# A change to a kernel

A Trainium2 kernel in raw Bass. Each change is traced through the code before it is run; then its result is given, and at the end why.

## The inputs

From the reference program:

~~~python
D_MODEL = 1024
BATCH = 1
SEQ = 512
DEPTH = 2
N_MIXERS = 2
N_CONV_LAYERS = (DEPTH + 1) // 2
N_SGU_LAYERS = DEPTH // 2
CONV_WIDTH = 3
SGU_WIDTH = 2 * D_MODEL
SGU_HEADS = 8
SGU_HEAD_DIM = SGU_WIDTH // SGU_HEADS
CHUNK = 128
N_EXPERTS = 16
N_GROUPS = 4
EXPERTS_PER_GROUP = N_EXPERTS // N_GROUPS
TOP_K = 2
EXPERT_FF = D_MODEL // 2
DEEPNORM_ALPHA = (2 * DEPTH) ** 0.25
DEEPNORM_BETA = (8 * DEPTH) ** -0.25
LN_EPS = 1e-5
kernel_name = 'hybrid_conv_sgu_grouped_moe_deepnorm'
_drawn_inputs = setup_inputs
def setup_inputs(seed: int = 0) -> dict:
    key = jax.random.key(seed)
    ks = jax.random.split(key, 20)
    f32 = jnp.float32
    D, E, F = D_MODEL, N_EXPERTS, EXPERT_FF
    nrm = lambda k, shape, scale: jax.random.normal(k, shape, f32) * scale
    return {
        'x': nrm(ks[0], (BATCH, SEQ, D), 1.0),
        'a_w_in': nrm(ks[1], (N_CONV_LAYERS, D, 3 * D), D ** -0.5),
        'a_conv_w': nrm(ks[2], (N_CONV_LAYERS, CONV_WIDTH, D), CONV_WIDTH ** -0.5),
        'a_w_out': nrm(ks[3], (N_CONV_LAYERS, D, D), D ** -0.5 * DEEPNORM_BETA),
        'b_w_in': nrm(ks[4], (N_SGU_LAYERS, D, 2 * SGU_WIDTH), D ** -0.5),
        'b_ln_g': 1.0 + nrm(ks[5], (N_SGU_LAYERS, SGU_WIDTH), 0.02),
        'b_ln_b': nrm(ks[6], (N_SGU_LAYERS, SGU_WIDTH), 0.02),
        'b_ws': nrm(ks[7], (N_SGU_LAYERS, SGU_HEADS, CHUNK, CHUNK), CHUNK ** -0.5),
        'b_bs': 1.0 + nrm(ks[8], (N_SGU_LAYERS, SGU_HEADS, CHUNK), 0.1),
        'b_w_out': nrm(ks[9], (N_SGU_LAYERS, SGU_WIDTH, D), SGU_WIDTH ** -0.5 * DEEPNORM_BETA),
        'router_w': nrm(ks[10], (D, E), D ** -0.5),
        'router_bias': nrm(ks[11], (E,), 0.01),
        'moe_w_gate': nrm(ks[12], (DEPTH, E, D, F), D ** -0.5),
        'moe_w_up': nrm(ks[13], (DEPTH, E, D, F), D ** -0.5),
        'moe_w_down': nrm(ks[14], (DEPTH, E, F, D), F ** -0.5 * DEEPNORM_BETA),
        'ln_mix_g': 1.0 + nrm(ks[15], (DEPTH, D), 0.02),
        'ln_mix_b': nrm(ks[16], (DEPTH, D), 0.02),
        'ln_ffn_g': 1.0 + nrm(ks[17], (DEPTH, D), 0.02),
        'ln_ffn_b': nrm(ks[18], (DEPTH, D), 0.02),
    }
def setup_inputs(seed=0):
    import zlib
    import numpy as np
    out = dict(_drawn_inputs(seed))
    spreads = {}
    factors = {'b_ln_g': 3.956, 'b_ln_b': 5.588}
    for name, (base, spread) in spreads.items():
        noise = np.random.default_rng([zlib.crc32(name.encode()), seed]).standard_normal(out[name].shape)
        drawn = base * np.exp(spread * noise) if base else spread * noise
        out[name] = __import__('jax').numpy.asarray(drawn.astype(out[name].dtype))
    for name, factor in factors.items():
        out[name] = (out[name] * factor).astype(out[name].dtype)
    return out
~~~

## The kernel

This version passes the check below. Parts that the changes do not touch are left out, as marked.

~~~python
import concourse.bass as bass
from concourse import mybir
from contextlib import ExitStack
F32 = mybir.dt.float32
F32R = mybir.dt.float32r
BF16 = mybir.dt.bfloat16
I32 = mybir.dt.int32
ALU = mybir.AluOpType
ACT = mybir.ActivationFunctionType
AX = mybir.AxisListType
P = 128
D = 1024
S = 512
NT = S // P
KD = D // P
BANK = 512
E = 16
T = 112
# ... lines 19 to 21 left out
KF = F // P
# ... lines 23 to 27 left out
KB = 1024
UN = 1024
RING = 8
# ... lines 31 to 75 left out
class Chain:
    def __init__(self, eng, sem):
        self.eng, self.sem, self.n, self.i, self.per = eng, sem, 0, 0, 0
    def post(self, ins):
        ins.then_inc(self.sem, 1)
        self.n += 1
    def sync(self):
        self.eng.wait_ge(self.sem, self.n if isinstance(self.i, int) else self.i * self.per + self.n)
    def step(self, ins):
        self.post(ins)
# ... lines 86 to 95 left out
def hybrid_decoder(nc, x, x_t, w_dense0, w_moe, w_dense1, conv_w, router_w, router_bias,
                   w_s, b_s, v_gain, v_bias, ln_par, out):
    ctx = ExitStack()
    with ctx:
# ... lines 100 to 113 left out
        hi = place("hi", [P, RING, UN], F32R)
        lo = place("lo", [P, RING, UN], F32R)
# ... lines 116 to 140 left out
        xgT_hi = place("xgT_hi", [P, KD, P], F32R, 16 * KB)
        xgT_lo = place("xgT_lo", [P, KD, P], F32R, 20 * KB)
        sgate = place("sgate", [P, F], F32, 24 * KB)
        hid = place("hid", [P, F], F32, 26 * KB)
        hT_hi = place("hT_hi", [P, KF, P], F32R, 28 * KB)
        hT_lo = place("hT_lo", [P, KF, P], F32R, 30 * KB)
        y_last = [[[place(f"y_last{l}_{q}_{part}", [P, D], F32R, o * KB) for part, o in zip(("hi", "lo"), offs)]
# ... lines 148 to 150 left out
        hT_last = [place(f"hT_last_{part}", [P, KF, P], F32R, o) for part, o in (("hi", 16 * KB), ("lo", 20 * KB))]
# ... lines 152 to 237 left out
        ps = ctx.enter_context(nc.psum_tensor("ps", [P, 8, BANK], F32))
# ... lines 239 to 348 left out
        def split_hi(act, n, step=0, i=0):
# ... lines 350 to 356 left out
            nc.scalar.activation(hi[:, s, :], flat(raw_units(n)), ACT.Copy).then_inc(hi_ready, 1)
        def wait_raw(eng, n):
            eng.wait_ge(raw_in[raw_slot(n) // 2], PAIRS[n] * 16)
        def split_lo(eng, n, step=0, i=0):
            s = slot_of(n)
            eng.wait_ge(hi_ready, at(LO, n, step, i))
            eng.tensor_tensor(lo[:, s, :], flat(raw_units(n)), hi[:, s, :], ALU.subtract).then_inc(lo_ready, 1)
        def passes(out_, a_hi, a_lo, b_hi, b_lo, first, last):
            nc.tensor.matmul(out_, a_hi, b_hi, start=first, stop=False)
            nc.tensor.matmul(out_, a_hi, b_lo, start=False, stop=False)
            return nc.tensor.matmul(out_, a_lo, b_hi, start=False, stop=last)
# ... lines 368 to 390 left out
        def rows_by_slot(chain, layer, es=slice(0, E)):
# ... lines 392 to 439 left out
        def overflow_pool(pool, layer, spare):
            o, load = over[layer], heavy(pool, layer)
            chain = Chain(pool, o.pool)
            def expert(turn, e):
                q = e + E * (turn - 1)
                src = idx[0:T, e:e + 1] if isinstance(e, int) else idx[0:T, bass.ds(e, 1)]
                chain.post(nc.gpsimd.tensor_copy(idx_col[0:T, 0:1], src))
# ... lines 447 to 560 left out
        def overflow_pe(pe, layer, load, soon, sum_by_slot, sum_half):
            o = over[layer]
            def expert(turn, e):
# ... lines 564 to 570 left out
                for k in range(EP):
# ... lines 572 to 581 left out
                    for u in range(2):
                        r = 2 * k + u
                        for h in range(2):
                            cols = slice(u * UN + h * BANK, u * UN + (h + 1) * BANK)
                            if r < GU:
                                ins = nc.tensor.matmul(ps[0:T, h, :], x_over[:, r, 0:T], w_over[layer][:, k % 2, cols],
                                                       start=(r == 0), stop=(r == GU - 1))
                            else:
                                ins = nc.tensor.matmul(ps[0:T, 2 + h, :], h_over[:, r - GU, 0:T], w_over[layer][:, k % 2, cols],
# ... lines 591 to 650 left out
                    step = 0 if isinstance(i, int) else 2 * EU
                    for k in range(GU // 2):
                        load_pair(gu0(layer, e + 1) + 2 * k, expert_pair(e + 1, i, k), step, i)
                    for k in range(DN // 2):
                        load_pair(dn0(layer, e) + 2 * k, expert_pair(e, i, GU // 2 + k), step, i)
                for k in range(GU // 2):
                    load_pair(gu0(layer, 0) + 2 * k, w_moe[layer, 0, k, :, :])
                turn(0)
                turn(1)
                with sp.Fori(0, 6) as i:
                    turn(2, i)
                    turn(3, i)
                turn(14)
                for k in range(DN // 2):
                    load_pair(dn0(layer, E - 1) + 2 * k, w_moe[layer, E - 1, GU // 2 + k, :, :])
            def sums(layer):
                def load(k, t):
                    sp.dma_start(Y[layer][k][t][:, :], y_rows[layer][k * S + t * P:k * S + (t + 1) * P, :]) \
                      .then_inc(tile1_in[k] if t else (first_in, second_in)[k][0], 16)
                wait_rows_out(sp, layer)
                for t in range(2 - layer):
                    if t == 1:
                        wait_lo(sp, dn0(layer, E - 1) + DN - 1)
                    for k in range(2):
                        load(k, t)
            experts(0)
            load_pair(V0, w_dense1[NC // 2, :, :])
            sums(0)
            for k in range(1, 8):
                load_pair(V0 + 2 * k, w_dense1[NC // 2 + k, :, :])
            for k in range(NC // 2):
                load_pair(U0 + 2 * k, w_dense1[k, :, :])
            for k in range(8):
                load_pair(SO0 + 2 * k, w_dense1[NC + k, :, :])
            experts(1)
            sums(1)
        @block.gpsimd
        def _(pool):
            chain = Chain(pool, pool_step)
            spare = pool.alloc_register("spare")
            for t_, v_ in ((eps, EPS), (ones_b, 1.0), (ones_f, 1.0), (warm, 1.0)):
                chain.post(nc.gpsimd.memset(t_[:, :], v_))
            chain.step(nc.gpsimd.memset(ch[:, 0:2], 0.0))
            chain.post(nc.gpsimd.affine_select(out=ident[:, :], in_=ones_f[:, :], compare_op=ALU.is_equal, fill=0.0,
                                               base=0, pattern=[[-1, P]], channel_multiplier=1))
            chain.post(nc.gpsimd.affine_select(out=tri[:, :], in_=ones_b[:, :], compare_op=ALU.is_ge, fill=0.0,
                                               base=0, pattern=[[1, P]], channel_multiplier=-1))
            chain.post(nc.gpsimd.affine_select(out=earlier[:, :, :],
                                               in_=ones_f[:, 0:G * G].rearrange("p (i j) -> p i j", i=G),
                                               compare_op=ALU.is_gt, fill=0.0,
                                               base=0, pattern=[[1, G], [-1, G]], channel_multiplier=0))
            chain.step(nc.gpsimd.iota(iota_i[:, :], pattern=[[1, P]], base=1, channel_multiplier=0))
            chain.step(nc.gpsimd.tensor_copy(iota_s[:, :], iota_i[:, :]))
            chain.step(nc.gpsimd.iota(iota_i[:, 0:NT], pattern=[[P, NT]], base=0, channel_multiplier=0))
            chain.step(nc.gpsimd.tensor_copy(tok_par[:, :, :, 0], iota_i[:, 0:NT, None].to_broadcast([P, NT, E])))
            chain.step(nc.gpsimd.iota(iota_i[:, 0:NT], pattern=[[0, NT]], base=0, channel_multiplier=1))
            chain.post(nc.gpsimd.tensor_copy(tok_par[:, :, :, 1], iota_i[:, 0:NT, None].to_broadcast([P, NT, E])))
            chain.step(nc.gpsimd.memset(tok_par[:, :, :, 2], 1.0))
            chain.step(nc.gpsimd.iota(iota_i[:, 0:E], pattern=[[1, E]], base=0, channel_multiplier=0))
            chain.step(nc.gpsimd.tensor_copy(e_num[:, :], iota_i[:, 0:E]))
            chain.step(nc.gpsimd.iota(iota_i[:, 0:1], pattern=[[0, 1]], base=S, channel_multiplier=1))
            chain.post(nc.gpsimd.tensor_copy(no_row[:, 0:1], iota_i[:, 0:1]))
            chain.step(nc.gpsimd.iota(iota_i[:, 1:2], pattern=[[0, 1]], base=-S, channel_multiplier=-1))
            nc.gpsimd.tensor_copy(no_row[:, 1:2], iota_i[:, 1:2]).then_inc(consts, 1)
            nc.gpsimd.memset(X[:, 0, :], 0.0).then_inc(consts, 1)
            pool.wait_ge(ws_in, 16)
            nc.gpsimd.affine_select(out=bsb[:, :, :], in_=ws_sum[:, :, :], compare_op=ALU.is_ge, fill=0.0,
                                    base=0, pattern=[[0, H], [-1, P]], channel_multiplier=1).then_inc(ws_masked, 1)
            def fetch(layer, c, i=0):
                e, b, n = plus(c, i), c % 2, plus(c + E * layer, i)
                if c + E * layer >= 2:
                    pool.wait_ge(xgT_ready, n - 1)
                    if gathers(layer, c) > 1:
                        pool.wait_ge(xg_in[b], 16 * (gathers(layer, c) - 1))
                gather(pool, b, idx[0:T, e:e + 1]).then_inc(xg_in[b], 16)
            def add_out(layer, c, i=0):
                e, b, n = plus(c, i), c % 2, plus(c + STORED * layer, i)
                pool.wait_ge(y_copied, n + 1)
                pool.wait_ge(slot_gate_ready, layer + 1)
                scatter(pool, layer, y[0:T, b, :], odx[0:T, e:e + 1]).then_inc(y_out[b], 16)
# ... lines 731 to 736 stand in the diff
                    fetch(layer, e)
                pool.wait_ge(idx_ready, 2 * layer + 2)
                def turn(e, i=0):
                    if e + 3 < E:
                        fetch(layer, e + 3, i)
                    if e:
                        add_out(layer, e - 1, i)
                pool.wait_ge(zero_out, 16 * 4)
                for e in range(STORED + 1):
                    turn(e)
                wait_rows_out(pool, layer)
                for t in range(2 - layer, NT):
                    pool.dma_start(X[:, t, :], y_rows[layer][t * P:(t + 1) * P, :], accum_op=ALU.add) \
                        .then_inc(first_in[t], 16)
                for t in range(2 - layer, NT):
                    pool.wait_ge(first_in[t], 16 if t == 1 else 16 * (layer + 1))
                    pool.dma_start(X[:, t, :], y_rows[layer][S + t * P:S + (t + 1) * P, :], accum_op=ALU.add) \
                        .then_inc(second_in[t], 16)
                    if layer == 0 and t == 2:
                        wait_lo(pool, V0 + 1)
                        pool.wait_ge(tile1_in[0], 16)
                        chain.step(nc.gpsimd.tensor_tensor(X[:, 1, :], X[:, 1, :], Y[0][0][1][:, :], ALU.add))
                        pool.wait_ge(tile1_in[1], 16)
                        nc.gpsimd.tensor_tensor(X[:, 1, :], X[:, 1, :], Y[0][1][1][:, :], ALU.add).then_inc(tile1_added, 1)
            experts(0)
            overflow_pool(pool, 0, spare)
            wait_rows_out(pool, 0)
            pool.wait_ge(sum_taken, 1)
            pool.dma_start(bsb[:, :, :].rearrange("p h i -> p (h i)"), b_s.partition_broadcast(P)).then_inc(bs_in, 16)
            pool.wait_ge(g_ready, 14)
            pool.dma_start(rgb[1][:, :], ln_par[1, 0, :, :].rearrange("g (k p) -> (g k) p", p=P)).then_inc(rgb_in[1], 16)
            experts(1)
            overflow_pool(pool, 1, spare)
            for t in range(NT - 1):
                pool.wait_ge(scaled, t + 1)
                pool.wait_ge(par_in, 32 * 4)
                nc.gpsimd.tensor_tensor(X[:, t, :], X[:, t, :], ffn_par[1][:, 1, :], ALU.add).then_inc(normed_p, 1)
        @block.scalar
        def _(act):
            preloads = Chain(act, act_step)
            def copy(o, i_):
                return nc.scalar.activation(o, i_, ACT.Copy)
            def preload(func):
                preloads.step(nc.scalar.activation(warm[:, :], eps[:, :], func))
            for c in range(4):
                act.wait_ge(xt_in[c], 16)
                copy(xT_hi[:, 2 * c:2 * c + 2, :], xT_raw[:, 2 * c:2 * c + 2, :]).then_inc(xt_hi, 1)
                if c == 0:
                    split_hi(act, 0)
            for n in (1, 2):
                split_hi(act, n)
            for o, i_ in ((rw[:, :, :], router_w), (rbias[:, :], router_bias.partition_broadcast(P)),
                          (cw[:, :, :], conv_w), (vg[:, :], v_gain), (vb[:, :], v_bias)):
                act.dma_start(o, i_).then_inc(small_in, 16)
            act.dma_start(rgb[0][:, :], ln_par[0, 0, :, :].rearrange("g (k p) -> (g k) p", p=P)).then_inc(rgb_in[0], 16)
            for n in range(3, CRING):
                split_hi(act, n)
            act.dma_start(ws_sum[:, :, :], w_s).then_inc(ws_in, 16)
            act.wait_ge(consts, 2)
            for l in (0, 1):
                for k in range(2):
                    act.dma_start(y_rows[l][k * S:(k + 1) * S, :].rearrange("(t p) d -> p t d", p=P),
                                  X[:, 0:1, :].to_broadcast([P, NT, D])).then_inc(zero_out, 16)
            def spatial_weights(dst):
                copy(dst[:, :, :].rearrange("p h i -> p (h i)"),
                     ps[:, 6:8, :].rearrange("p b n -> p (b n)")).then_inc(ws_copied, 1)
            def conv_tile(c, i, ahead):
                j = plus(c, i)
                for n in ahead[:-1]:
                    split_hi(act, n, CRING, i)
                act.wait_ge(unit_used, plus(3 * c + 3, i, 6))
                if c:
                    act.wait_ge(bz_ready, j)
                copy(cgate[:, :], ps[:, 3 * (c % 2) + 1, :]).then_inc(c_ready, 1)
                split_hi(act, ahead[-1], CRING, i)
                act.wait_ge(bz_ready, j + 1)
                copy(tile_of(bz_hi, j), z[:, :]).then_inc(bz_hi_ready, 1)
            conv_tile(0, 0, (6, 7, 8))
            act.wait_ge(ws_tr, 1)
            spatial_weights(wcT)
# ... lines 817 to 850 left out
            def experts(layer):
                m0 = E * layer
                def x_hi(c, i=0):
                    act.wait_ge(xgT_ready, plus(c + m0 + 1, i))
                    copy(xgT_hi[:, :, 0:T], slots(ps[:, 5:7, :])).then_inc(xgT_hi_ready, 1)
# ... lines 856 to 863 left out
                def h_hi(c, i=0, dst=hT_hi):
# ... lines 865 to 891 left out
                def last_turns():
# ... lines 893 to 897 left out
                    h_hi(E - 1, dst=hT_last[0])
# ... lines 899 to 1030 left out
        def _(dve):
# ... lines 1032 to 1071 left out
            def router_weights(layer):
# ... lines 1073 to 1076 left out
                chain.post(nc.vector.tensor_copy(scr[layer]["c2"][:, :], r_sum[layer][:, 1, :]))
# ... lines 1078 to 1088 left out
            def half_moments(t, h):
                chain.post(nc.vector.bn_stats(stats[:, h, :], X[:, t, h * BANK:(h + 1) * BANK]))
            def moments(q, t):
                for h in range(2):
                    chain.post(nc.vector.bn_stats(stats[:, h, :], X[:, t, h * BANK:(h + 1) * BANK]))
# ... lines 1094 to 1098 left out
            def norm(q, t, par, n_par, last_step=True, src=None, parts=1):
# ... lines 1100 to 1110 left out
                for c in range(parts):
                    cols = slice(c * n, (c + 1) * n)
                    nc.vector.scalar_tensor_tensor(out=X[:, t, cols], in0=X[:, t, cols], scalar=rstd[:, t:t + 1],
                                                   in1=par[:, 1, cols], op0=ALU.mult, op1=ALU.add).then_inc(normed, 1)
            def mixed(layer, t):
                def take(cols, src, n):
                    nc.vector.scalar_tensor_tensor(out=X[:, t, cols], in0=X[:, t, cols], scalar=ALPHA, in1=src,
# ... lines 1118 to 1142 left out
            def route(layer, t):
# ... lines 1144 to 1152 left out
                chain.post(nc.vector.tensor_tensor(scr[layer]["beats"][:, :, :, 0, :], other, mine, ALU.is_gt))
# ... lines 1154 to 1163 left out
                chain.post(nc.vector.tensor_tensor(scr[layer]["gbeats"][:, :, 0, :], other, mine, ALU.is_gt))
# ... lines 1165 to 1230 left out
            def experts(layer):
                m0 = E * layer
                def x_lo(c, i=0):
                    dve.wait_ge(xgT_hi_ready, plus(c + m0 + 1, i))
                    nc.vector.tensor_tensor(xgT_lo[:, :, 0:T], slots(ps[:, 5:7, :]), xgT_hi[:, :, 0:T], ALU.subtract) \
# ... lines 1236 to 1243 left out
                def h_lo(c, i=0, parts=(hT_hi, hT_lo)):
# ... lines 1245 to 1260 left out
                def last_turns():
# ... lines 1262 to 1266 left out
                    h_lo(E - 1, parts=hT_last)
                    def y_lo(q, cols, src):
                        dve.wait_ge(yl_hi_ready, 3 * layer + q)
                        last = min(q - 1, 1)
                        nc.vector.scalar_tensor_tensor(out=y_last[layer][last][1][0:T, cols], in0=src,
                                                       scalar=slot_gate[0:T, E - 2 + last:E - 1 + last],
                                                       in1=y_last[layer][last][0][0:T, cols], op0=ALU.mult,
# ... lines 1274 to 1304 left out
            def combine(layer):
# ... lines 1306 to 1314 left out
                def first_tile():
                    for h in range(2):
                        cols = slice(h * BANK, (h + 1) * BANK)
                        dve.wait_ge(sum_ready, SUMS[0] * layer + h + 1)
                        ins = nc.vector.tensor_tensor(X[:, 0, cols], X[:, 0, cols], ps[:, SB[layer][0] + h, :], ALU.add)
# ... lines 1320 to 1324 left out
                        chain.post(nc.vector.bn_stats(stats[:, h, :], X[:, 0, cols]))
# ... lines 1326 to 1334 left out
                def moments_of_sum(t):
                    for h in range(2):
                        dve.wait_ge(sum_ready, SUMS[0] + 2 * t + h + 1)
                        chain.post(nc.vector.bn_stats(stats[:, h, :], ps[:, SB[1][t] + h, :]))
# ... lines 1339 to 1368 left out
            def v_part(half, t, b):
                nb = 2 * half + b
                dve.wait_ge(v_copied, 2 * NT * half + 2 * t + b + 1)
                chain.post(nc.vector.bn_stats(v_parts[:, t, nb, :], V[:, 4 * nb:4 * nb + 4, t, :]))
# ... lines 1373 to 1380 left out
            for t in range(NT):
                ins = nc.vector.bn_aggr(mv[:, t, :], v_parts[:, t, :, :].rearrange("p a b -> p (a b)"))
                if t < NT - 1:
                    chain.post(ins)
# ... lines 1385 to 1441 left out
        def _(pe):
            def conv_tile(c, i=0):
# ... lines 1444 to 1446 left out
                for g in range(3):
# ... lines 1448 to 1450 left out
                    for k in range(KD):
# ... lines 1452 to 1454 left out
                        ins = passes(ps[:, 3 * (c % 2) + g, :], hi[:, s, w], lo[:, s, w], xT_hi[:, k, :], xT_lo[:, k, :],
# ... lines 1456 to 1489 left out
            def mix(layer, t, between):
# ... lines 1491 to 1497 left out
                for m, (k, h, n) in enumerate(steps):
                    s = slot_of(n)
                    if layer == 0:
# ... lines 1501 to 1508 left out
                        cols, bank = slice(h * BANK, (h + 1) * BANK), (6, 0)[t % 2] + h
                        last_of_unit = h == 1
                        first, last = k == 0, k == KD - 1
                    else:
# ... lines 1513 to 1515 left out
                        cols, bank = slice((k % 2) * BANK, (k % 2 + 1) * BANK), 4 + t
                        last_of_unit = k % 2 == 1
                        first, last = k == 0, k == NC - 1
                    ins = passes(ps[:, bank, :], a_hi, a_lo, hi[:, s, cols], lo[:, s, cols], first, last)
# ... lines 1520 to 1550 left out
                dst = ps[:, LGB[layer], 160:160 + E]
                for u in range(t):
                    nc.tensor.matmul(dst, ones_b[:, :], sel[:, u, :], start=(u == 0), stop=False)
                nc.tensor.matmul(dst, tri[:, :], sel[:, t, :], start=(t == 0), stop=True).then_inc(pos_ready, 1)
            def first_rows(layer, t):
                pe.wait_ge(normed, NORMS * layer + t + 1)
                pe.wait_ge(hot0_ready, NT * layer + t + 1)
                for k in range(KD):
                    ins = nc.tensor.matmul(ps[:, 5 + k // 4, (k % 4) * P:(k % 4) * P + T], X[:, t, k * P:(k + 1) * P],
                                           scr[layer]["hot0"][:, t, :], start=(t == 0 and k % 4 == 0), stop=(t == NT - 1),
                                           skip_group_check=True)
                if t == NT - 1:
                    ins.then_inc(xgT_ready, 1)
            def first_ids(layer, t):
                pe.wait_ge(hot_ready, 2 * NT * layer + t + 1)
                ins = sum_by_slot(hot[layer][t], IDA[layer], t, 0, 3, range(NA))
                if t == NT - 1:
                    ins.then_inc(ids_ready, 1)
            def counts(layer):
                for u in range(NT):
                    ins = nc.tensor.matmul(ps[:, LGB[layer], 192:192 + E], ones_b[:, :], sel[:, u, :],
                                           start=(u == 0), stop=(u == NT - 1))
                ins.then_inc(cnt_ready, 1)
            def sum_by_slot(onehot, bank, t, first, n, es=range(E)):
                for e in es:
                    ins = nc.tensor.matmul(ps[:, bank, n * e:n * (e + 1)], onehot[:, e, :],
                                           tok_par[:, t, e, first:first + n],
                                           start=(t == 0 and e == es[0]), stop=(t == NT - 1), skip_group_check=True)
                return ins
            def gates_to_slots(layer, t):
                if t == 0:
                    pe.wait_ge(gates_done, layer + 1)
                pe.wait_ge(hot_ready, 2 * NT * layer + NT + t + 1)
                ins = sum_by_slot(hot[layer][t], 7, t, 0, 7)
                if t == NT - 1:
                    ins.then_inc(gates_by_slot, 1)
            def mix_and_route(layer):
                def T_(t):
                    def f():
                        if layer == 0 and t == NT - 1:
                            turn_tile(t, TRB[layer], first_wait=lambda h: pe.wait_ge(mix_taken, NT + h))
                            return
                        pe.wait_ge(mix_taken, (NT + 1) * layer + t + 1)
                        turn_tile(t, TRB[layer])
                    return f
                L = lambda t: lambda: logits(layer, t)
                C = lambda t: lambda: positions(layer, t)
                mix(layer, 0, {})
                mix(layer, 1, {0: (T_(0),), 1: (L(0),)})
                mix(layer, 2, {0: (C(0), T_(1)), 1: (L(1),)})
                mix(layer, 3, {0: (C(1), T_(2)), 1: (L(2),)})
                positions(layer, 2)
                T_(3)()
                first_rows(layer, 0)
                logits(layer, 3)
                first_rows(layer, 1)
                first_ids(layer, 0)
                first_ids(layer, 1)
                first_rows(layer, 2)
                first_ids(layer, 2)
                positions(layer, 3)
                first_rows(layer, 3)
                first_ids(layer, 3)
            def experts(layer):
                m0 = E * layer
                def turn_x(c, i=0):
                    pe.wait_ge(xg_in[c % 2], plus(16 * gathers(layer, c), i, 16))
                    if c + m0:
                        pe.wait_ge(xgT_lo_ready, plus(c + m0, i))
                    for k in range(KD):
                        ins = nc.tensor.transpose(ps[:, 5 + k // 4, (k % 4) * P:(k % 4) * P + T],
                                                  xg[0:T, c % 2, k * P:(k + 1) * P], ident[0:T, 0:T])
                    ins.then_inc(xgT_ready, 1)
                def gate_up(c, step=0, i=0, between=None):
                    pe.wait_ge(xgT_lo_ready, plus(c + m0 + 1, i))
                    if c + m0:
                        pe.wait_ge(hid_ready, plus(c + m0, i))
                    for k in range(GU):
                        n = gu0(layer, c) + k
                        s = slot_of(n)
# ... lines 1631 to 1637 stand in the diff
                            between(k)
                def turn_h(c, i=0):
                    pe.wait_ge(hid_ready, plus(c + m0 + 1, i))
                    if c + m0:
                        pe.wait_ge(hT_lo_ready, plus(c + m0, i))
                    for k in range(KF):
                        ins = nc.tensor.transpose(ps[:, 4, k * P:k * P + T], hid[0:T, k * P:(k + 1) * P],
                                                  ident[0:T, 0:T])
                    ins.then_inc(hT_ready, 1)
                def down(c, step=0, i=0, units=range(DN)):
                    pe.wait_ge(hT_lo_ready, plus(c + m0 + 1, i))
                    if c + m0:
                        pe.wait_ge(y_copied, plus(c + STORED * layer, i))
                    for k in units:
                        n = dn0(layer, c) + k
                        s = slot_of(n)
# ... lines 1654 to 1660 stand in the diff
                    pe.wait_ge(xgT_lo_ready, E * (layer + 1))
                    pe.wait_ge(slot_gate_ready, layer + 1)
                    pe.wait_ge(hT_lo_ready, E * (layer + 1))
                    for h in range(2):
                        cols = slice(h * BANK, (h + 1) * BANK)
                        for k in range(DN):
# ... lines 1667 to 1673 stand in the diff
                        if h == 0:
                            ins.then_inc(half_done, 1)
                def turned_hot():
                    pe.wait_ge(xg_in[1], 16 * gathers(layer, 1))
                    pe.wait_ge(idx_ready, 2 * layer + 1)
                    pe.wait_ge(most_ready, layer + 1)
                    for q in range(2):
                        for t in range(NT):
                            ins = nc.tensor.matmul(ps[0:T, 2 + q, t * P:(t + 1) * P], hot[layer][t][:, E - 2 + q, 0:T],
                                                   ident_b[layer][:, :], start=True, stop=True)
                    ins.then_inc(hotT_in, 1)
                def turn(e, i=0):
                    step = 0 if isinstance(i, int) else 2 * EU
                    gate_up(e + 1, step, i)
                    turn_x(e + 2, i)
                    down(e, step, i)
                    turn_h(e + 1, i)
                def gate_up_first():
                    pe.wait_ge(xgT_hi_ready, m0 + 1)
                    pe.wait_ge(xgT_lo_ready, m0 + 1)
                    def product(k, h):
                        n = gu0(layer, 0) + k
                        return nc.tensor.matmul(ps[0:T, h, :], x0[:, k, 0:T], flat(raw_units(n))[:, h * F:(h + 1) * F],
                                                start=(k == 0), stop=(k == GU - 1))
                    for k in range(GU - 2):
                        wait_raw(pe, gu0(layer, 0) + k)
                        product(k, 0)
                        product(k, 1).then_inc(unit_used, 1)
                        if k == 4:
                            counts(layer)
                    turn_x(1)
                    wait_raw(pe, gu0(layer, 0) + GU - 1)
                    product(GU - 2, 0)
                    product(GU - 1, 0).then_inc(half_done, 1)
                    for k in (GU - 2, GU - 1):
                        product(k, 1).then_inc(unit_used, 1)
                gate_up_first()
                turn_h(0)
                gate_up(1, between=lambda k: gates_to_slots(layer, (k - 1) // 2) if k % 2 else None)
                turned_hot()
                turn_x(2)
                pe.wait_ge(hotT_ready, layer + 1)
                down(0)
                turn_h(1)
                turn(1)
                with pe.Fori(0, 6) as i:
                    turn(2, i)
                    turn(3, i)
                soon = pe.mark_branch_hint_location()
                gate_up(E - 1)
                down(E - 2, units=range(0, DN // 2))
                turn_h(E - 1)
                down(E - 2, units=range(DN // 2, DN))
                down_last()
                return soon
            def sum_half(layer, t, h, lasts=(0, 1)):
                for q in lasts:
                    for part in range(2):
                        ins = nc.tensor.matmul(ps[:, SB[layer][t] + h, :], hotT[layer][0:T, q, t * P:(t + 1) * P],
                                               y_last[layer][q][part][0:T, h * BANK:(h + 1) * BANK],
                                               start=(q == 0 and part == 0), stop=(q == 1 and part == 1))
                return ins
            def sum_of(layer, t):
                sum_half(layer, t, 0)
                return sum_half(layer, t, 1)
            def own_rows(t, h):
                nc.tensor.matmul(ps[:, SB[1][t] + h, :], ident[:, :], X[:, t, h * BANK:(h + 1) * BANK], start=False, stop=False)
            def sums_and_overflow(layer, soon):
                load = heavy(pe, layer)
                pe.wait_ge(yl_lo_ready, 3 * layer + 1)
                sum_half(layer, 0, 0, (0,))
                pe.wait_ge(yl_lo_ready, 3 * layer + 2)
                sum_half(layer, 0, 0, (1,)).then_inc(sum_ready, 1)
                sum_half(layer, 0, 1, (0,))
                pe.wait_ge(yl_lo_ready, 3 * layer + 3)
                sum_half(layer, 0, 1, (1,)).then_inc(sum_ready, 1)
                overflow_pe(pe, layer, load, soon, sum_by_slot, sum_half)
                if layer == 0:
                    for t in (1, 2):
                        sum_of(0, t).then_inc(sum_ready, 1)
# ... lines 1754 to 1768 left out
            def v_tile(half, t, between=None):
# ... lines 1770 to 1776 left out
                for b in range(2):
                    for m in range(4):
# ... lines 1779 to 1784 left out
                        for kk in range(2):
                            k, cols = 2 * m + kk, slice(kk * BANK, (kk + 1) * BANK)
                            ins = passes(ps[:, VB[half][t] + b, :], xT_hi[:, k, tok], xT_lo[:, k, tok],
                                         hi[:, s, cols], lo[:, s, cols], k == 0, k == KD - 1)
# ... lines 1789 to 1794 left out
            def u_tile(a):
# ... lines 1796 to 1799 left out
                for k in range(KD):
                    w = slice(k * P, (k + 1) * P)
                    ins = passes(ps[:, a % 4, :], hi[:, s, w], lo[:, s, w], xT_hi[:, k, :], xT_lo[:, k, :],
# ... lines 1803 to 1840 left out
            for m in range(8):
# ... lines 1842 to 1849 left out
                for kk in range(2):
                    k = 2 * m + kk
                    pe.wait_ge(g_lo_ready, k + 1)
                    for t in range(NT):
                        tok, cols = slice(t * P, (t + 1) * P), slice(kk * BANK, (kk + 1) * BANK)
                        a_hi, a_lo = (part[:, tok] for part in gated(k))
                        ins = passes(ps[:, t, :], a_hi, a_lo, hi[:, s, cols], lo[:, s, cols], k == 0, k == NC - 1)
# ... lines 1857 to 1866 left out
def kernel(**inputs):
# ... lines 1868 to 1872 left out
    cols = lambda w: w.reshape(KD, P, -1, P).transpose(2, 1, 0, 3).reshape(-1, P, UN)
    conv_in = cols(a["a_w_in"][0]).reshape(3, KD, P, UN).transpose(1, 0, 2, 3).reshape(N_CONV, P, UN)
# ... lines 1875 to 1878 left out
    w_dense1 = _pairs(np.concatenate([cols(b_in[:, :SGU]), blocks(b_in[:, SGU:]), blocks(a["b_w_out"][0])]))
# ... lines 1880 to 1908 left out
~~~

## The check

Each version is built for the chip and then run in the instruction-level simulator with its race detector on. The run must end, and the outputs must be finite and agree with the reference within bounds. A version can fail by a data race, a semaphore race, a deadlock, NaN or inf, wrong values, a read of memory that it has not written, or a refusal by the build. The simulator fills memory that was never written with NaN and refuses most reads of bytes that still belong to an earlier tile. The race detector takes semaphore waits and drains, with what follows from them, as order. Queue order serves between TensorE's matmuls and transposes, except in the row-tile case below; on another engine it does not order a compute instruction's write after an earlier compute instruction's read, whatever the distance. It also counts as data races, when nothing orders them, two engines on one PSUM bank and 32-partition quadrant, reads included; two matmuls from different row tiles of one tiling mode into one bank and quadrant; and two Pool instructions in which different Q7 cores both read or both write the same 16 partitions, the cores being counted from each operand's start partition. A wait on an engine's compute instruction covers its earlier compute instructions. Most reads of SBUF or PSUM bytes last written under another tensor's name are refused, padding included.

## Change 1, to the kernel above

~~~diff
--- before.py
+++ after.py
@@ -731,6 +731,8 @@
             def experts(layer):
                 for t in range(NT):
                     pool.wait_ge(xrow_out[t], 16 * (layer + 1))
+                for side in (xgT_hi, xgT_lo, hT_hi, hT_lo):
+                    chain.post(nc.gpsimd.memset(side[:, :, T:P], 0.0))
                 chain.step(nc.gpsimd.tensor_copy(ident_b[layer][:, :], ident[:, :]))
                 pool.wait_ge(idx_ready, 2 * layer + 1)
                 for e in range(1, NA):
@@ -1631,7 +1633,7 @@
                         wait_lo(pe, n, step, i)
                         for h in range(2):
                             cols = slice(h * F, (h + 1) * F)
-                            ins = passes(ps[0:T, h, :], xgT_hi[:, k, 0:T], xgT_lo[:, k, 0:T], hi[:, s, cols], lo[:, s, cols],
+                            ins = passes(ps[:, h, :], xgT_hi[:, k, :], xgT_lo[:, k, :], hi[:, s, cols], lo[:, s, cols],
                                          k == 0, k == GU - 1)
                         ins.then_inc(unit_used, 1)
                         if between is not None:
@@ -1654,7 +1656,7 @@
                         wait_lo(pe, n, step, i)
                         for h in range(2):
                             cols = slice(h * BANK, (h + 1) * BANK)
-                            ins = passes(ps[0:T, 2 + h, :], hT_hi[:, k, 0:T], hT_lo[:, k, 0:T], hi[:, s, cols], lo[:, s, cols],
+                            ins = passes(ps[:, 2 + h, :], hT_hi[:, k, :], hT_lo[:, k, :], hi[:, s, cols], lo[:, s, cols],
                                          k == 0, k == DN - 1)
                         ins.then_inc(unit_used, 1)
                 def down_last():
@@ -1667,7 +1669,7 @@
                             n = dn0(layer, E - 1) + k
                             s = slot_of(n)
                             wait_lo(pe, n)
-                            ins = passes(ps[0:T, 6 + h, :], hT_last[0][:, k, 0:T], hT_last[1][:, k, 0:T], hi[:, s, cols],
+                            ins = passes(ps[:, 6 + h, :], hT_last[0][:, k, :], hT_last[1][:, k, :], hi[:, s, cols],
                                          lo[:, s, cols], k == 0, k == DN - 1)
                             if h == 1:
                                 ins.then_inc(unit_used, 1)
~~~

### Trace

1. Diff, in order.
   - Pool `experts(layer)`: four memsets of columns `T:P` (112 to 127) of `xgT_hi`, `xgT_lo`, `hT_hi`, `hT_lo`, each posted on `chain`.
   - `gate_up`: stationary widened from `0:T` to 128 columns; output becomes all partitions of banks 0 and 1.
   - `down`: the same for `hT_hi`/`hT_lo`, output banks 2 and 3.
   - `down_last`: the same for `hT_last[0]`/`hT_last[1]`, output banks 6 and 7. No semaphore count changes in the PE hunks.

2. Operand shapes. With T = 112 and P = 128, `xgT_hi[:, k, :]` is [128, 128] and the moving slice is [128, 512], so the output is [128, 512] fp32: one 2 KiB bank. That is legal for TensorE. The memsets go to SBUF, which Pool may write.

3. Do the wider outputs enter a new quadrant? Partitions 0 to 111 already touch the quadrant 96 to 127. The Trainium skill's PSUM page states that a first matmul clears the bank over every quadrant written, so the cleared region is unchanged. The bank and quadrant set that other engines must avoid is unchanged too.

4. Who writes the pad of `xgT_hi` and `xgT_lo` before `gate_up(1)` reads it? ScalarE writes `copy(xgT_hi[:, :, 0:T], ...)` and VectorE writes `xgT_lo[:, :, 0:T]`; both leave 112 to 127 alone. The memsets supply those columns, under the same names, so the data exists.

5. Are the memsets ordered before PE? They are posted, then `chain.step(... ident_b ...)` follows on Pool. The rest of `step` lies in lines left out; the constants' chain of `iota` then `tensor_copy` over `iota_i` needs it to wait on the chain count, and four posts raise `n` by four along with the semaphore. The gathers come after, and `turn_x(1)` waits `xg_in[1]` before `gate_up(1)`. Given that waiting step, PE's read follows the memsets.

6. Could the memsets hit bytes still in use from the mixing phase? Pool has waited `xrow_out[t]` for all four tiles at `16 * (layer + 1)`, so every tile was mixed, normalised and sent out first. Which other tensors share 16 to 32 KB in that window is in lines left out, so nothing is concluded against it.

7. `down`: `hT_hi` sits at 28 KB with KF = 512 / 128 = 4, so 4 * 128 * 4 = 2 KB, up to 30 KB; `hT_lo` is 30 to 32 KB. Their pads are set by the memset under their own names, and `down(0)` comes after `gate_up(1)`. No printed tensor is placed over these bytes between layers' memset and use. `y_last` offsets are not printed.

8. `down_last`: who writes columns 112 to 127 of `hT_last[0]` and `hT_last[1]`? The declaration is `place(f"hT_last_{part}", [P, KF, P], F32R, o)` with offsets 16 and 20 KB, the same offsets as `xgT_hi` and `xgT_lo`. The memset list is `(xgT_hi, xgT_lo, hT_hi, hT_lo)`; `hT_last` is not in it.

9. Bytes: row k of `hT_last_hi` starts at 16 KB + 512k, its pad at 448 to 511 of that row. For k = 0..3 these are exactly the pad bytes of `xgT_hi` rows 0..3. Numerically they hold zero, but they were written under the name `xgT_hi`. The check refuses most reads of bytes last written under another tensor's name, padding included.

10. Could `h_hi(E - 1, dst=hT_last[0])` or `h_lo(E - 1, parts=hT_last)` write all 128 columns? Their bodies are left out and unchanged. Their source is what `turn_h` transposes into bank 4: `ps[:, 4, k * P:k * P + T]`, 112 columns per k. The former reader took only `0:T`, and the new memsets on `hT_hi` show that the same two functions leave 112 to 127 of their ordinary target unwritten. No printed line writes the pad of `hT_last`.

11. Layer 0's `down_last` is reached on every schedule, after `hT_lo_ready` reaches 16. Its first `passes` reads `hT_last[0][:, 0, :]`, including columns 112 to 127. The waits there order the 0:T writes only and cannot change ownership of the pad.

12. Weighing: widths, banks and the ordinary expert path hold on the printed lines. The certain fault is the read of `hT_last` padding in layer 0's last expert, bytes that belong to `xgT_hi`/`xgT_lo`. A race of a memset with an unseen neighbour is possible but unsupported. The forecast is a refused read at `down_last`.

Verdict before the run: it reads memory that it has not written, or goes out of bounds (chance of passing: 6 in 100).

### Result

The version was refused by the build.

~~~text
AssertionError: memset: ap has dtype dt.float32r, which MEMSET cannot write (the compiler back end fails NEFF generation with NCC_IXCG864, an ISA check); memset a float32 bitcast of the access pattern instead, ap.bitcast(dt.float32), which fills it with the constant's float32 bits (a float32r matmul truncates the low 12 mantissa bits of whatever the tile holds)
  line 1908, in kernel: hybrid_decoder(nc, *args, out)
  line 687, in hybrid_decoder: @block.gpsimd
  line 763, in _: experts(0)
  line 735, in experts: chain.post(nc.gpsimd.memset(side[:, :, T:P], 0.0))
~~~

## Trying a fix

The message names the Pool line `chain.post(nc.gpsimd.memset(side[:, :, T:P], 0.0))`. All four tensors of its list are placed as F32R, a dtype MEMSET cannot write, so change 1's new line stops the build in `experts(0)`. The repair can fill the same bytes through a float32 view. Two later faults likely belong to the same pads. Steps 8 to 10 hold: nothing fills columns 112 to 127 of `hT_last`, which `down_last` now reads. They need a fill under that name, after expert 15's `gate_up` has read `xgT_hi` and `xgT_lo`; VectorE can do it before its last `h_lo`, whose count `down_last` already awaits. The Pool fills also follow only `xrow_out`, which likely does not cover routing on TensorE; behind `idx_ready` they follow the slot sums.

~~~diff
--- before.py
+++ after.py
@@ -732,8 +732,9 @@
                 for t in range(NT):
                     pool.wait_ge(xrow_out[t], 16 * (layer + 1))
-                for side in (xgT_hi, xgT_lo, hT_hi, hT_lo):
-                    chain.post(nc.gpsimd.memset(side[:, :, T:P], 0.0))
                 chain.step(nc.gpsimd.tensor_copy(ident_b[layer][:, :], ident[:, :]))
                 pool.wait_ge(idx_ready, 2 * layer + 1)
+                for side in (xgT_hi, xgT_lo, hT_hi, hT_lo):
+                    chain.post(nc.gpsimd.memset(side[:, :, T:P].bitcast(F32), 0.0))
+                chain.sync()
                 for e in range(1, NA):
                     fetch(layer, e)
@@ -1267,4 +1268,7 @@
                     hidden(E - 1)
                     own_lo(n0 + 2 * DN - 1)
+                    dve.wait_ge(hid_ready, E * (layer + 1))
+                    for side in hT_last:
+                        nc.vector.memset(side[:, :, T:P].bitcast(F32), 0.0)
                     h_lo(E - 1, parts=hT_last)
                     def y_lo(q, cols, src):
~~~

The float32 view removes the refused dtype. `chain.sync()` completes the fills before the gather that `turn_x(1)` awaits, and `hid_ready` at 16 per layer puts the `hT_last` fills after the reads of `xgT` pads. Their completion is covered by the awaited `hT_lo_ready`. The main risk is a tensor placed in left-out lines, such as `x0` or router scratch, still in use under the Pool fills. No semaphore gains an increment except the chain's own. Chance of passing: 60 in 100.

The patched version passed the check.

The run confirms that the float32 view lifts the refusal and that the widened version, `hT_last` filled, passes; the patched version was not run on a chip. It cures the fault and keeps the whole change. The move behind `idx_ready` rests on left-out lines: "Two later faults" counts as faults a refused read and a race, and no run showed either. No run tested the move, the `hid_ready` wait or the `hT_last` fill alone.

## Why change 1 failed

The build refuses a memset whose access pattern is float32r. The rule comes from the message. The float32 view is a cure, since the bits of 0.0 are all zero and truncation leaves them so. Before the change these lines were safe because the stationary slices ended at `0:T`, so no pad had to be filled or read.

The trace in hindsight. Step 2 stopped short. Its sentence "The memsets go to SBUF, which Pool may write" is true, but it checks the memory and not the dtype. Steps 4 and 7 are false where they take the pads as supplied by those memsets. The visible passing memsets go to tiles such as `X[:, 0, :]`, `ch` and `warm`, never to a tensor that is printed as F32R. The dtypes of those tiles are not printed, so the contrast could only raise the question.

Step 11 calls the `hT_last` read reached "on every schedule"; no program was built from change 1, so none reached it. Step 12 is false on both sides: the ordinary expert path did not hold, since the refused memset belongs to it, and the fault that it calls certain is not the one that stopped the build. Steps 8 to 10 still point at a likely second fault, which was never run. The patched version does not have it, because VectorE fills the pads of `hT_last` under that name before `down_last` reads them.

To carry over. When a change adds a memset, look up the declared dtype of the tile it fills: a float32r access pattern is refused by the build, and a float32 bitcast is a cure.
